# Transformer block: adaptive norms, gated linear attention, gMLP and MLP

A Trainium2 kernel in Tile, and a series of changes to it. Each change is traced through the code, then its result is given.

The kernel runs one transformer block over 1056 tokens, 1024 of a prompt and 32 of a sample, cut into blocks of 384, 384 and 288. Weight units of 1024 columns are loaded by DMA, `split` divides each, except the adaptive-norm units, into a float32r high part and a remainder, and the three products in `PASS` accumulate in PSUM. The pools `pa`, `pb` and `pd` follow one another for the input norm and part of gMLP, for the rest of gMLP, gated attention and block 0 of the output projection, and for the MLP and final norm. Python generators held by `Order` interleave these streams as the code is written, and `lambda` yields hold a stream back until counters such as `elem` or `normed` are high enough. The tensor engine issues in written order, while Tile orders the other engines, hands out slots per tag and adds the semaphores.

## The inputs

The reference program's inputs, by name, type and shape:

~~~text
x_prompt: float32 [1, 1024, 1024]
x_sample: float32 [1, 32, 1024]
state_gla: float32 [1, 1, 4, 64, 128]
c_prompt: float32 [1, 1024]
c_sample: float32 [1, 1024]
ln_in_g: float32 [1024]
ln_in_b: float32 [1024]
w_ada: float32 [1, 1024, 6144]
b_ada: float32 [1, 6144]
w_in: float32 [1, 1024, 2576]
w_gate2: float32 [1, 16, 256]
b_gate2: float32 [1, 256]
gla_norm_g: float32 [1, 128]
gmlp_ln_g: float32 [1, 512]
gmlp_ln_b: float32 [1, 512]
w_spatial: float32 [1, 4, 128, 128]
b_spatial: float32 [1, 4, 128]
w_o: float32 [1, 1024, 1024]
b_o: float32 [1, 1024]
ln1_g: float32 [1, 1024]
ln1_b: float32 [1, 1024]
w_up: float32 [1, 1024, 4096]
b_up: float32 [1, 4096]
w_down: float32 [1, 4096, 1024]
b_down: float32 [1, 1024]
ln2_g: float32 [1, 1024]
ln2_b: float32 [1, 1024]
~~~

## The kernel

This version passes the check below. Parts that the changes do not touch are left out, as marked.

~~~python
import math
from contextlib import ExitStack
import numpy as np
import concourse.bacc as _bacc
import concourse.bass as bass
import concourse.tile as tile
from concourse import mybir
from concourse.bass_utils import run_bass_kernel_spmd as _run
F32 = mybir.dt.float32
F32R = mybir.dt.float32r
U32 = mybir.dt.uint32
AF = mybir.ActivationFunctionType
ALU = mybir.AluOpType
AX = mybir.AxisListType
PSUM = bass.MemoryType.PSUM
DRAM = bass.MemoryType.DRAM
P = 128
D = 1024
T = 1056
KT = 8
ALPHA = 2.0 ** 0.25
LN_EPS = 1e-5
RMS_EPS = 1e-6
GCLAMP = -640.0
RSH = 2.0 ** -16
BLK = [(0, 384), (384, 384), (768, 288)]
WIN = [[(0, 128, 0), (128, 128, 0), (256, 128, 0)],
       [(0, 128, 0), (128, 128, 0), (256, 128, 0)],
       [(0, 128, 0), (128, 128, 0), (256, 32, 1)]]
SEG = [[(0, 384, 0)], [(0, 384, 0)], [(0, 256, 0), (256, 32, 1)]]
PV = {}
_o = 0
for _n, _w in (("c_p", 8), ("c_s", 8), ("b_ada", 48), ("ln_in_g", 8), ("ln_in_b", 8), ("b_o", 8),
               ("ln1_g", 8), ("ln1_b", 8), ("b_down", 8), ("b_up", 32), ("b_gate2", 2), ("gla_norm_g", 1)):
    PV[_n] = (_o, _w)
    _o += _w
NPV = _o
U_Q, U_K, U_R, U_ZU, U_V, U_ZV, U_O, U_UP, U_DN, U_ADA = 0, 2, 4, 8, 12, 16, 20, 28, 60, 92
NU = 92 + 48
class Order:
    def __init__(self):
        self.now = 0.0
        self.streams = []
    def add(self, gen, prio):
        s = [prio, self.now, gen, None]
        self.streams.append(s)
        self.streams.sort(key=lambda x: x[0])
        return s
    def run(self, until):
        while until in self.streams:
# ... lines 51 to 74 left out
def cost(n):
    return max(n / 2.4, 106.0) + 2.0
def build(tc, io):
    nc = tc.nc
    V, S, G, PE, DM = nc.vector, nc.scalar, nc.gpsimd, nc.tensor, nc.sync
    order = Order()
    ctx = ExitStack()
    with ctx:
        ctx.enter_context(tc.manual_schedule(engines={mybir.EngineType.PE}))
        cst = ctx.enter_context(tc.tile_pool(name="cst", bufs=1))
        actp = ctx.enter_context(tc.tile_pool(name="actp", bufs=1))
        dram = ctx.enter_context(tc.tile_pool(name="dram", bufs=1, space=DRAM))
        sm = ctx.enter_context(tc.tile_pool(name="sm", bufs=4))
        wp = ctx.enter_context(tc.tile_pool(name="wp", bufs=1))
        cur = {}
        bufs_of = {"t1": 2, "tmp": 2}
        def mm():
            return cur["ps"].tile([P, 512], F32, tag="mm", name="mm", bufs=cur["mm"])
        pv = cst.tile([P, NPV], F32, name="pv")
        DM.dma_start(pv, io["pv"])
        ident = cst.tile([P, P], F32, name="ident")
        DM.dma_start(ident, io["ident"])
        mhalf = cst.tile([P, 1], F32, name="mhalf")
        V.memset(mhalf, -0.5)
        def col(name, k, n=1):
            o = PV[name][0]
            return pv[:, o + k:o + k + n]
        def colb(ap, w):
            return ap.rearrange("p (k o) -> p k o", o=1).to_broadcast([P, w, 2])
        def bc2(name, k=0, w=None):
            w = w or PV[name][1]
            return colb(col(name, k, w), w)
        def split(hl, st):
            S.copy(hl[:, 0], st)
            V.tensor_tensor(hl[:, 1], st, hl[:, 0].bitcast(F32), ALU.subtract)
        class Units:
            def __init__(self, us):
                self.us, self.raw, self.hl, self.i = us, [], [], 0
            def ahead(self, nl, ns):
                while len(self.raw) < min(nl, len(self.us)) or len(self.hl) < min(ns, len(self.us)):
                    if len(self.raw) - len(self.hl) < 2 and len(self.raw) < min(nl, len(self.us)):
                        st = wp.tile([P, 1024], F32, tag="wst", name="wst", bufs=2)
                        DM.dma_start(st, io["w"][self.us[len(self.raw)]])
                        self.raw.append(st)
                    else:
                        hl = wp.tile([P, 2, 1024], F32R, tag="whl", name="whl", bufs=3)
                        split(hl, self.raw[len(self.hl)])
                        self.hl.append(hl)
            def get(self, u, n=1):
                assert self.us[self.i] == u, (self.us[self.i], u)
                r0 = self.i
                self.i += n
                self.ahead(r0 + 5, r0 + 3)
                return self.hl[r0:self.i] if n > 1 else self.hl[r0]
        sc = cst.tile([P, KT, 32], F32, name="sc")
# ... lines 130 to 132 left out
        mod = cst.tile([P, 48, 2], F32, name="mod")
        def ada_half(pt, h, units):
            for k in range(KT):
                g = k % 4
                PE.matmul(pt[32 * g:32 * g + 32, 256 * h:256 * h + 256], sc[:, k],
                          units[k // 4][:, 256 * (k % 4):256 * (k % 4) + 256],
                          start=(k < 4), stop=(k >= 4), tile_position=(0, 32 * g))
        def ada_ev(pt, pool, bufs):
            ev = pool.tile([P, 512], F32, tag="ge", name="adaev", bufs=bufs)
            V.tensor_copy(ev, pt)
            return ev
        def ada_fin(ev, t0s):
            tp = mm()
            for t in range(4):
                PE.transpose(tp[:, 128 * t:128 * t + 128], ev[:, 128 * t:128 * t + 128], ident)
            tv = tp.rearrange("p (t g c) -> p t c g", t=4, g=4)
            for h, t0 in enumerate(t0s):
                dst = mod[:, t0:t0 + 2, :]
                V.tensor_reduce(dst, tv[:, 2 * h:2 * h + 2, 0:2, :], AX.X, ALU.add)
                V.tensor_tensor(dst, dst, bc2("b_ada", t0, 2), ALU.add)
        def modc(c, k=0, w=8):
            return mod[:, 8 * c + k:8 * c + k + w, :]
        def vec(name):
            return cst.tile([P, KT, 2], F32, name=name)
        def row_stats(src, n):
            st = sm.tile([P, 2, 6], F32, tag="bst", name="bst")
            for i, s_ in enumerate(src):
                V.bn_stats(st[:n, i], s_)
            mv = sm.tile([P, 2], F32, tag="mv", name="mv")
            V.bn_aggr(mv[:n], st[:n, :len(src)])
            rs = sm.tile([P, 1], F32, tag="rs", name="rs")
            G.tensor_scalar(rs[:n], mv[:n, 1:2], LN_EPS, None, ALU.add)
            G.tensor_tensor(rs[:n], rs[:n], mhalf[:n], ALU.pow)
            nb = sm.tile([P, 1], F32, tag="nb", name="nb")
            V.tensor_scalar(nb[:n], mv[:n, 0:1], rs[:n], -1.0, ALU.mult, ALU.mult)
            return rs, nb
        def turn(tiles, b, k):
            pt = mm()
            for (off, n, _), t in zip(WIN[b], tiles):
                PE.transpose(pt[:, off:off + n], t[:n, 128 * k:128 * k + 128], ident[:n, :n])
            return pt
        def split_affine(dst, pt, k, b, av, cv, tmp):
            for off, n, c in SEG[b]:
                V.tensor_scalar(tmp[:, off:off + n], pt[:, off:off + n], av[:, k, c:c + 1], cv[:, k, c:c + 1],
                                ALU.mult, ALU.add)
            for off, n, c in SEG[b]:
                S.activation(dst[:, 0, k, off:off + n], pt[:, off:off + n], AF.Identity,
                             scale=av[:, k, c:c + 1], bias=cv[:, k, c:c + 1])
            n = BLK[b][1]
            G.tensor_tensor(dst[:, 1, k, :n], tmp[:, :n], dst[:, 0, k, :n].bitcast(F32), ALU.subtract)
        PASS = ((0, 0), (0, 1), (1, 0))
        def fm_mm(pt, hl, act, n, korder, done):
            ks = list(korder)
            for i, k in enumerate(ks):
                for j, (a, b_) in enumerate(PASS):
                    PE.matmul(pt[:, :n], hl[:, a, 128 * k:128 * k + 128], act[:, b_, k, :n],
                              start=(i == 0 and j == 0), stop=(i == 7 and j == 2))
                if i % 2 == 1:
                    if i == 7:
                        done(pt)
                    yield 6 * cost(n), 0
        def fm_tile(hl, act, n, done, korder=range(KT)):
            yield from fm_mm(mm(), hl, act, n, korder, done)
        def tm_part(pt, hls, act, off, n, width, ks):
            per = 1024 // width
            for k in ks:
                hl, kk = hls[k // per], k % per
                for j, (a, b_) in enumerate(PASS):
                    PE.matmul(pt[:n, :width], act[:, a, k, off:off + n],
                              hl[:, b_, width * kk:width * kk + width],
                              start=(k == 0 and j == 0), stop=(k == 7 and j == 2))
        hT = [actp.tile([P, 2, KT, BLK[b][1]], F32R, tag=f"act{b}", name=f"hT{b}") for b in range(3)]
        mix = [None] * 3
        base = dram.tile([KT, P, T], F32, name="base")
        def proj_act(u0, ms, func, pool, tag):
            for m in ms:
                hl = wu.get(u0 + m)
                for b in range(3):
                    n = BLK[b][1]
                    def done(pt):
                        if func == AF.Gelu:
                            ge = pool.tile([P, 384], F32, tag=tag, name="gu", bufs=bufs_of[tag])
                            S.activation(ge[:, :n], pt[:, :n], func)
                            V.tensor_tensor(mix[b][:, 4 + m], mix[b][:, 4 + m], ge[:, :n], ALU.mult)
                        else:
                            S.activation(mix[b][:, m], pt[:, :n], func)
                    yield from fm_tile(hl, hT[b], n, done)
        a1, c1 = vec("a1"), vec("c1")
        ag, ab = cst.tile([P, KT], F32, name="ag"), cst.tile([P, KT], F32, name="ab")
# ... lines 222 to 229 left out
        with tc.tile_pool(name="pa", bufs=1, reuse_waits="tile") as pa, \
                tc.tile_pool(name="psa", bufs=1, space=PSUM, reuse_waits="tile") as psa:
# ... lines 232 to 234 left out
            def loaded(key, nbytes):
                sent[0] = max(sent[0], order.now) + nbytes / 290.0
                at[key] = sent[0] + 3000.0
            def load_x(b, wi, t):
                off, n, _ = WIN[b][wi]
                s0 = BLK[b][0] + off
                DM.dma_start(t[:n], io["x"][s0:s0 + n])
                xs[b, wi] = t
                loaded(("x", b, wi), n * 4096)
            def x_tile():
                return pa.tile([P, D], F32, tag="x", name="x", bufs=5)
            def norm_x(b, wi):
                n, t = WIN[b][wi][1], xs[b, wi]
                rs, nb = row_stats([t[:n, 0:512], t[:n, 512:1024]], n)
                S.activation(t[:n], t[:n], AF.Identity, scale=rs[:n], bias=nb[:n])
            f0 = actp.tile([P, 3, 1024], F32, tag="fm0", name="st0")
            f1 = actp.tile([P, 3, 1024], F32, tag="fm1", name="st1")
            f2 = actp.tile([P, 2, 1024], F32, tag="fm2", name="st2")
            stage = [f0[:, i] for i in range(3)] + [f1[:, i] for i in range(3)] + [f2[:, i] for i in range(2)]
            for _ in range(3):
                t = wp.tile([P, 2, 1024], F32, tag="whl", name="wst2", bufs=3)
                stage += [t[:, 0], t[:, 1]]
            ua, zraw, zvw = [], [], []
            def load_ada(kp):
                r = []
                for i, (cb, j) in enumerate(((4 + kp, 0), (4 + kp, 1), (kp, 0), (kp, 1))):
                    if not stage:
                        f = actp.tile([P, 2, 1024], F32, tag="fm0", name="st3")
                        stage.extend([f[:, 0], f[:, 1]])
                    t = stage.pop(0)
                    DM.dma_start(t, io["w"][U_ADA + 2 * cb + j])
                    r.append(t)
                ua.append(r)
                loaded(("ada", kp), 4 * 524288)
            def load_zv(i):
                st = wp.tile([P, 1024], F32, tag="wst", name="wst", bufs=2)
                DM.dma_start(st, io["w"][U_ZV + i])
                zraw.append(st)
                loaded(("zv", i), 524288)
# ... lines 274 to 286 left out
            wsT = pa.tile([P, 4, 128], F32, name="wsT")
            DM.dma_start(wsT, io["wsT"])
            tril = pa.tile([P, 128], F32, name="tril")
            DM.dma_start(tril, io["trilT"])
            gl_g = pa.tile([P, 512], F32, name="gl_g")
            gl_b = pa.tile([P, 512], F32, name="gl_b")
            DM.dma_start(gl_g, io["gmlp_g"].to_broadcast([P, 512]))
            DM.dma_start(gl_b, io["gmlp_b"].to_broadcast([P, 512]))
            bsp = pa.tile([P, 4, 128], F32, name="bsp")
            DM.dma_start(bsp, io["b_sp"].to_broadcast([P, 512]).rearrange("p (g i) -> p g i", g=4))
            loaded("consts", 10 * 131072)
            def x_late():
                yield lambda: adak[0] >= 3
                for a_, b_ in (((1, 2), (2, 0)), ((2, 1), (2, 2))):
                    t = wp.tile([P, 2, 1024], F32, tag="whl", name="xw", bufs=3)
                    load_x(*a_, t[:, 0])
                    load_x(*b_, t[:, 1])
# ... lines 304 to 322 left out
            def x_rows():
                for b in range(3):
                    for wi in range(3):
                        yield lambda: ("x", b, wi) in at
                        yield at["x", b, wi]
                        norm_x(b, wi)
                        yield 0, 500
                        xn[b, wi] = 1
            def zv_split():
                for i in range(4):
                    yield at["zv", i]
                    hl = pa.tile([P, 2, 1024], F32R, tag="zvw", name="zvw", bufs=4)
                    split(hl, zraw[i])
                    zvw.append(hl)
                yield at["consts"]
                V.tensor_tensor(wsT, wsT, tril.rearrange("p (o i) -> p o i", o=1).to_broadcast([P, 4, 128]), ALU.mult)
            def to_h():
                for b in range(3):
# ... lines 341 to 344 left out
                    for k in range(KT):
                        yield lambda: adak[0] > k // 2
                        pt = turn([xs[b, wi] for wi in range(3)], b, k)
                        tmp = pa.tile([P, 384], F32, tag="t1", name="t1", bufs=2)
                        split_affine(hT[b], pt, k, b, a1, c1, tmp)
                        bs = pa.tile([P, 384], F32, tag="bs", name="bs", bufs=2)
# ... lines 351 to 355 left out
            def mix_tiles():
                if not mixed[0]:
                    mixed[0] = 1
                    mix[:] = [actp.tile([P, KT, BLK[b][1]], F32, tag=f"fm{b}", name=f"mix{b}") for b in range(3)]
            def zv_rows(pt, b, off, n, c):
                ge = pa.tile([P, 512], F32, tag="ge", name="ge", bufs=3)
                S.activation(ge[:n], pt[:n], AF.Gelu)
                rs, nb = row_stats([ge[:n]], n)
                V.tensor_scalar(ge[:n], ge[:n], rs[:n], nb[:n], ALU.mult, ALU.add)
                G.tensor_tensor(ge[:n], ge[:n], gl_g[:n], ALU.mult)
                V.tensor_tensor(ge[:n], ge[:n], gl_b[:n], ALU.add)
                if c:
                    DM.dma_start(io["v_s"], ge[:n])
                return ge
            def zv_mix(ge, b, off, n):
                mix_tiles()
                sp = mm()
                for g in range(4):
                    PE.matmul(sp[:, 128 * g:128 * g + n], ge[:n, 128 * g:128 * g + 128], wsT[:n, g, :n],
                              start=True, stop=True)
                V.tensor_tensor(mix[b][:, 4:8, off:off + n],
                                sp.rearrange("p (g i) -> p g i", g=4)[:, :, :n], bsp[:, :, :n], ALU.add)
            spat = [0]
            def zv_tail(pt, b, wi):
                off, n, c = WIN[b][wi]
                ge = zv_rows(pt, b, off, n, c)
                yield 0, 7000
                zv_mix(ge, b, off, n)
                yield 900, 0
                spat[0] += 1
            def zv_main():
# ... lines 387 to 405 left out
                yield lambda: spat[0] >= 7
                yield from proj_act(U_ZU, (0,), AF.Gelu, pa, "t1")
                yield lambda: spat[0] == 9
            def prefetch():
                yield lambda: hk[2] == 8
                wu.ahead(2, 2)
# ... lines 412 to 420 left out
        with tc.tile_pool(name="pb", bufs=1, reuse_waits="tile") as pb, \
                tc.tile_pool(name="psb", bufs=1, space=PSUM, reuse_waits="tile") as psb:
            cur["ps"], cur["mm"] = psb, 4
            wgl = pb.tile([P, KT, 16], F32, name="wgl")
            wg2 = pb.tile([96, 256], F32, name="wg2")
            wgr = pb.tile([P, KT, 32], F32R, name="wgr")
            msk = pb.tile([P, 4, 32], U32, name="msk")
            ones = pb.tile([P, P], F32, name="ones")
            cb_ = pb.tile([P, 3], F32, name="cb")
            glr = pb.tile([96, 384], F32, name="glr")
            att_t = [pb.tile([P, 2, 128], F32, name=f"att{i}") for i in range(2)]
            cmp_t = [pb.tile([P, 2, 32], F32, name=f"cmp{i}") for i in range(2)]
            DM.dma_start(wgl, io["w_glr"])
            DM.dma_start(wg2, io["w_g2"])
            DM.dma_start(msk, io["msk"])
            def consts_b():
                V.tensor_copy(wgr[:, :, 0:16], wgl)
                V.tensor_tensor(wgr[:, :, 16:32], wgl, wgr[:, :, 0:16].bitcast(F32), ALU.subtract)
                G.memset(ones, 1.0)
                G.memset(cb_[:, 0:1], 1.0)
                G.memset(cb_[:, 1:2], RMS_EPS * RSH)
                G.memset(cb_[:, 2:3], 0.5 * math.log(RSH))
                for t in att_t + cmp_t:
                    G.memset(t, 0.0)
            exp_set = []
            def act(*a, **k):
                with tc.issue_after(exp_set[0]):
                    S.activation(*a, **k)
            class Pair:
                def __init__(self, p):
                    self.p = p
                    self.q, self.k, self.v, self.b, self.dd = [], [], [], [], []
                    self.st = [pb.tile([P, 128], F32, name=f"st{p}{c}") for c in range(2)]
                    DM.dma_start(self.st[1], io["state"][128 * p:128 * p + 128])
                    self.elem = 0
                    self.out = 0
                    self.normed = 0
            prs = [Pair(0), Pair(1)]
            def tmp384(name):
                return pb.tile([P, 384], F32, tag="tmp", name=name, bufs=2)
            def proj_glr():
                for b in range(3):
                    n = BLK[b][1]
                    pt = mm()
                    for k in range(KT):
                        for j in range(2):
                            PE.matmul(pt[:32, :n], wgr[:, k], hT[b][:, j, k, :n], start=(k == 0 and j == 0),
                                      stop=(k == 7 and j == 1))
                    V.tensor_copy(glr[32 * b:32 * b + 32, :n], pt[:32, :n])
                    yield 16 * cost(n), 0
            def proj_qk(pr, which):
                lst = getattr(pr, which)
                hl = wu.get((U_Q if which == "q" else U_K) + pr.p)
                for b in range(3):
                    n = BLK[b][1]
                    if pr.p and b > 0:
                        yield lambda: prs[0].elem >= 3 * b
                    def done(pt):
                        t = pb.tile([P, 384], F32, tag=which, name=which, bufs=4)
                        if which == "q":
                            S.mul(t[:, :n], pt[:, :n], 0.125)
                        else:
                            S.copy(t[:, :n], pt[:, :n])
                        lst.append(t)
                    yield from fm_tile(hl, hT[b], n, done)
            def proj_v(pr):
                hls = wu.get(U_V + 2 * pr.p, 2)
                for b in range(3):
                    for wi, (off, n, c) in enumerate(WIN[b]):
# ... lines 490 to 492 left out
                        for ks in ((0, 1, 2, 3), (4, 5, 6, 7)):
                            tm_part(pt, hls, hT[b], off, n, 256, ks)
                            if ks[0]:
                                t = pb.tile([P, 256], F32, tag="v", name="v", bufs=9)
                                S.copy(t[:n], pt[:n, :256])
                                pr.v.append(t)
                            yield 12 * cost(256), 0
            def gate(pr):
                p = pr.p
                for b in range(3):
                    n = BLK[b][1]
                    yield lambda: prs[0].elem + prs[1].elem >= 3 * (3 * p + b - 1)
                    pt = mm()
                    r = slice(32 * b, 32 * b + 32)
                    PE.matmul(pt[:, :n], wg2[r, 128 * p:128 * p + 128], glr[r, :n], start=True, stop=True,
                              tile_position=(32 * b, 0))
                    e = tmp384("e")
                    bg = col("b_gate2", p)
                    S.activation(e[:, :n], pt[:, :n], AF.Abs, bias=bg)
                    act(e[:, :n], e[:, :n], AF.Exp, scale=-1.0)
                    act(e[:, :n], e[:, :n], AF.Ln, bias=cb_[:, 0:1])
                    g = tmp384("g")
                    V.tensor_scalar(g[:, :n], pt[:, :n], bg, 0.0, ALU.add, ALU.min)
                    V.tensor_tensor(g[:, :n], g[:, :n], e[:, :n], ALU.subtract)
                    bb = pb.tile([P, 384], F32, tag="b", name="b", bufs=4)
                    for off, w, _ in WIN[b]:
                        V.tensor_tensor_scan(bb[:, off:off + w], ones[:, :w], g[:, off:off + w], 0.0, ALU.mult, ALU.add)
                    dd = pb.tile([P, 2, 384], F32, tag="dd", name="dd", bufs=2)
                    gv = g[:, :n].rearrange("p (n s) -> p n s", s=4)
                    dv = [dd[:, i, :n].rearrange("p (n s) -> p n s", s=4) for i in range(2)]
                    V.tensor_scalar(g[:, :n], g[:, :n], GCLAMP, None, ALU.max)
                    G.tensor_tensor(dv[0][:, :, 1:2], gv[:, :, 1:2], gv[:, :, 1:2], ALU.subtract)
                    G.tensor_scalar(dv[0][:, :, 0:1], gv[:, :, 1:2], -1.0, None, ALU.mult)
                    G.tensor_scalar(dv[0][:, :, 2:3], gv[:, :, 2:3], 1.0, None, ALU.mult)
                    G.tensor_tensor(dv[0][:, :, 3:4], gv[:, :, 2:3], gv[:, :, 3:4], ALU.add)
                    G.tensor_scalar(dd[:, 1, :n], dd[:, 0, :n], -1.0, None, ALU.mult)
                    pr.b.append(bb)
                    pr.dd.append(dd)
                    yield 4 * cost(n), 0
            R16 = 1.0 / 16.0
            LV = (64, 32, 16, 8, 4)
            def elem(pr, b, wi):
                off, w, _ = WIN[b][wi]
                cs = slice(off, off + w)
                q, k, bb, dd = pr.q[b][:, cs], pr.k[b][:, cs], pr.b[b][:, cs], pr.dd[b][:, :, cs]
                l0 = 0 if w == 128 else 2
                z = pb.tile([P, 5, 128], F32, tag="z", name="z", bufs=2)
                x = pb.tile([P, 4, 128], F32, tag="xx", name="xx", bufs=2)
                el = pb.tile([P, 1], F32, tag="el", name="el", bufs=2)
                last = bb[:, w - 1:w]
                G.tensor_tensor(x[:, 2, :w], last.to_broadcast([P, w]), bb, ALU.subtract)
                zs = [z[:, i, :w].rearrange("p (n h s) -> p n h s", h=2, s=LV[i]) for i in range(5) if i >= l0]
                hv = lambda t, s: t.rearrange("p (n h s) -> p n h s", h=2, s=s)
                for i in range(l0, 5):
                    s = LV[i]
                    zz, bv, nn = zs[i - l0], hv(bb, s), w // (2 * s)
                    pvt = bv[:, :, 0, s - 1:s].to_broadcast([P, nn, s])
                    G.tensor_tensor(zz[:, :, 1], bv[:, :, 1], pvt, ALU.subtract)
                    G.tensor_tensor(zz[:, :, 0], pvt, bv[:, :, 0], ALU.subtract)
                act(x[:, 0:2, :w], dd, AF.Exp, scale=R16)
                act(x[:, 2, :w], x[:, 2, :w], AF.Exp, scale=R16)
                act(x[:, 3, :w], bb, AF.Exp, scale=R16)
                act(el, last, AF.Exp, scale=R16)
                act(z[:, l0:5, :w], z[:, l0:5, :w], AF.Exp, scale=R16)
                V.tensor_tensor(x[:, 0, :w], x[:, 0, :w], q, ALU.mult)
                V.tensor_tensor(x[:, 1, :w], x[:, 1, :w], k, ALU.mult)
                for i in range(l0, 5):
                    s = LV[i]
                    zz = zs[i - l0]
                    V.tensor_tensor(zz[:, :, 1], zz[:, :, 1], hv(q, s)[:, :, 1], ALU.mult)
                    V.tensor_tensor(zz[:, :, 0], zz[:, :, 0], hv(k, s)[:, :, 0], ALU.mult)
                G.tensor_tensor(x[:, 2, :w], x[:, 2, :w], k, ALU.mult)
                G.tensor_tensor(x[:, 3, :w], x[:, 3, :w], q, ALU.mult)
                pr.elem += 1
                return z, x, el
            wcount = [0]
            def gram(pr, b, wi, zx):
                off, w, c = WIN[b][wi]
                z, x, el = zx
                gw = wcount[0]
                wcount[0] += 1
                att, cmp = att_t[gw % 2], cmp_t[gw % 2]
                gt = psb.tile([P, 2, 512], F32, tag="g", name="gt", bufs=1)
                for hd in range(2):
                    r = slice(64 * hd, 64 * hd + 64)
                    for li in range(4):
                        kz, qz = (z[:, li + 2], z[:, li + 2]) if li < 3 else (x[:, 1], x[:, 0])
                        for g in range(w // 32):
                            cs = slice(32 * g, 32 * g + 32)
                            PE.matmul(gt[32 * g:32 * g + 32, hd, 32 * li:32 * li + 32], kz[r, cs], qz[r, cs],
                                      start=True, stop=True, tile_position=(64 * hd, 32 * g))
                    if w == 128:
                        PE.matmul(gt[0:64, hd, 128:192], z[r, 0, 0:64], z[r, 0, 64:128],
                                  start=True, stop=True, tile_position=(64 * hd, 0))
                        for g in range(2):
                            o2 = 64 * g
# ... lines 589 to 592 left out
                ks = pb.tile([P, 128], F32, tag="ks", name="ks", bufs=2)
# ... lines 594 to 602 left out
                for g in range(w // 32):
                    V.tensor_copy(att[32 * g:32 * g + 32, :, 32 * g:32 * g + 32], cmp[32 * g:32 * g + 32])
                return att, ks
            def outp(pr, b, wi, zx, ak, o):
                off, w, c = WIN[b][wi]
                z, x, el = zx
                att, ks = ak
                vt = pr.v[3 * b + wi]
# ... lines 611 to 613 left out
                for hd in range(2):
                    PE.matmul(ds[64 * hd:64 * hd + 64, :128], ks[:w, 64 * hd:64 * hd + 64],
                              vt[:w, 128 * hd:128 * hd + 128], start=True, stop=True, tile_position=(0, 64 * hd))
                for hd in range(2):
                    ov = o[hd][:, off:off + w]
                    r = slice(64 * hd, 64 * hd + 64)
                    if not first:
                        PE.matmul(ov, st[r], x[r, 3, :w], start=True, stop=False, tile_position=(64 * hd, 0))
                    PE.matmul(ov, vt[:w, 128 * hd:128 * hd + 128], att[:w, hd, :w], start=first, stop=True)
                if first:
                    V.tensor_copy(st, ds[:, :128])
                else:
                    V.scalar_tensor_tensor(st, st, el, ds[:, :128], ALU.mult, ALU.add)
                if c == 1 or (b == 2 and wi == 1):
                    DM.dma_start(io["st_s" if c else "st_p"][128 * pr.p:128 * pr.p + 128], st)
                pr.out += 1
            def gla_norm(pr, b, obs):
                n = BLK[b][1]
                sqs = []
                for hd in range(2):
                    sq = pb.tile([P, 384], F32, tag="sq", name="sq", bufs=3)
                    S.activation(sq[:, :n], obs[hd][:, :n], AF.Square)
                    sqs.append(sq)
                yield 0, 1500
                for hd in range(2):
                    ob, sq = obs[hd], sqs[hd]
                    ms = mm()
                    PE.matmul(ms[:, :n], ones, sq[:, :n], start=True, stop=True)
                    act(sq[:, :n], ms[:, :n], AF.Ln, scale=RSH / 128, bias=cb_[:, 1:2])
                    act(sq[:, :n], sq[:, :n], AF.Exp, scale=-0.5, bias=cb_[:, 2:3])
                    mx = mix[b][:, 2 * pr.p + hd]
                    nw = pb.tile([P, 384], F32, tag="sq", name="nw", bufs=3)
                    V.scalar_tensor_tensor(nw[:, :n], ms[:, :n], 128 * RMS_EPS, sq[:, :n], ALU.add, ALU.mult)
                    V.tensor_tensor(nw[:, :n], nw[:, :n], sq[:, :n], ALU.mult)
                    G.tensor_tensor(mx, mx, sq[:, :n], ALU.mult)
                    V.tensor_scalar(nw[:, :n], nw[:, :n], -0.5 / 128, 1.5, ALU.mult, ALU.add)
                    G.tensor_tensor(mx, mx, nw[:, :n], ALU.mult)
                    V.scalar_tensor_tensor(mx, ob[:, :n], col("gla_norm_g", 0), mx, ALU.mult, ALU.mult)
                    yield 4 * cost(n), 0
                yield 0, 2000
                pr.normed += 1
            def gla(pr):
                nxt = None
                for b in range(3):
                    o = [psb.tile([P, 512], F32, tag="o", name="o", bufs=2) for _ in range(2)]
                    for wi in range(3):
                        if nxt is None:
                            yield lambda: len(pr.v) >= 1 and len(pr.dd) >= 1 and len(pr.q) >= 1
                            nxt = elem(pr, 0, 0)
                            yield 0, 4000
# ... lines 664 to 668 left out
                        if j < 9:
                            yield lambda: len(pr.dd) > j // 3 and len(pr.q) > j // 3 and len(pr.v) > j
                            nxt = elem(pr, j // 3, j % 3)
                        yield 0, 2500
                        outp(pr, b, wi, zx, ak, o)
                        if wi == 2:
                            n = BLK[b][1]
                            obs = []
                            for hd in range(2):
                                ob = pb.tile([P, 384], F32, tag="ob", name="ob", bufs=2)
# ... lines 679 to 684 left out
            def ada_stream():
                for i in range(8):
                    cb = (8, 10, 16, 18, 12, 14, 20, 22)[i]
                    pt = mm()
                    for h in range(2):
                        us = []
                        for j in range(2):
                            t = pb.tile([P, 1024], F32, tag="wad", name="wad", bufs=2)
# ... lines 693 to 704 left out
            ag1 = cst.tile([P, KT], F32, name="ag1")
            def mod_vectors():
                V.tensor_scalar(G1, modc(2), 1.0, None, ALU.add)
                V.tensor_tensor(gb1, G1, bc2("b_o"), ALU.mult)
                V.scalar_tensor_tensor(a2, modc(4), 1.0, bc2("ln1_g"), ALU.add, ALU.mult)
                V.scalar_tensor_tensor(c2, modc(4), 1.0, bc2("ln1_b"), ALU.add, ALU.mult)
                V.tensor_tensor(c2, c2, modc(3), ALU.add)
                V.tensor_scalar(G2, modc(5), 1.0, None, ALU.add)
                V.tensor_tensor(c3, G2, bc2("b_down"), ALU.mult)
                V.scalar_tensor_tensor(c3, bc2("ln1_b"), ALPHA, c3, ALU.mult, ALU.add)
                V.tensor_scalar(ag1, col("ln1_g", 0, 8), ALPHA, None, ALU.mult)
            mhl, y = [None] * 3, [None] * 3
            KO = (4, 5, 6, 7, 0, 1, 2, 3)
            def mix_split(b):
                yield lambda: prs[1].normed > b
                t = actp.tile([P, 2, KT, BLK[b][1]], F32R, tag=f"act{b}", name=f"mhl{b}")
                for k in KO:
                    S.copy(t[:, 0, k], mix[b][:, k])
                    V.tensor_tensor(t[:, 1, k], mix[b][:, k], t[:, 0, k].bitcast(F32), ALU.subtract)
                    yield 0, 500
                mhl[b] = t
                y[b] = actp.tile([P, KT, BLK[b][1]], F32, tag=f"fm{b}", name=f"y{b}")
            def out_proj(b, pool):
                yield lambda: mhl[b] is not None
                s0, n = BLK[b]
                for m in range(KT):
                    hl = wu.get(U_O + m)
                    bt = pool.tile([P, 384], F32, tag="tmp", name="bt", bufs=bufs_of["tmp"])
                    DM.dma_start(bt[:, :n], base[m, :, s0:s0 + n])
                    def done(pt):
                        for off, w, c in SEG[b]:
                            S.activation(y[b][:, m, off:off + w], pt[:, off:off + w], AF.Identity,
                                         scale=G1[:, m, c:c + 1], bias=gb1[:, m, c:c + 1])
                        G.tensor_tensor(y[b][:, m], y[b][:, m], bt[:, :n], ALU.add)
                    yield from fm_tile(hl, mhl[b], n, done, KO)
            def main_b():
                yield from proj_act(U_ZU, (1, 2, 3), AF.Gelu, pb, "tmp")
                consts_b()
                yield from proj_act(U_R, range(4), AF.Silu, pb, "tmp")
                exp_set.append(tc.keep_in_program_order(S.preload_act_table_set("natural_log_exp_and_others")).ins)
                yield from proj_glr()
                order.add(gate(prs[0]), 1)
                yield from proj_qk(prs[0], "k")
# ... lines 748 to 757 left out
                for b in range(3):
                    order.add(mix_split(b), 4)
                yield from out_proj(0, pb)
                yield lambda: mhl[2] is not None
            m = order.add(main_b(), 6)
            order.add(ada_stream(), 5)
            order.run(m)
        with tc.tile_pool(name="pd", bufs=1, reuse_waits="tile") as pd, \
                tc.tile_pool(name="psd", bufs=1, space=PSUM, reuse_waits="tile") as psd:
            cur["ps"], cur["mm"] = psd, 8
            bufs_of["tmp"] = 3
            h2, acc = [None] * 3, [None] * 3
            def to_rows(src, off, n):
                pts = []
                for hf in range(2):
                    pt = mm()
                    for kk in range(4):
                        PE.transpose(pt[:n, 128 * kk:128 * kk + 128], src[:, 4 * hf + kk, off:off + n], ident)
                    pts.append(pt)
                rs, nb = row_stats([pt[:n] for pt in pts], n)
                t = pd.tile([P, D], F32, tag="row", name="row", bufs=4)
                for hf in range(2):
                    S.activation(t[:n, 512 * hf:512 * hf + 512], pts[hf][:n], AF.Identity, scale=rs[:n], bias=nb[:n])
                return t
            def norm1(b):
                tl = []
                for off, n, _ in WIN[b]:
                    tl.append(to_rows(y[b], off, n))
                    yield 900, 3000
                yield 0, 2500
                h2b = actp.tile([P, 2, KT, BLK[b][1]], F32R, tag=f"act{b}", name=f"h2{b}")
                accb = actp.tile([P, KT, BLK[b][1]], F32, tag=f"fm{b}", name=f"acc{b}")
                for k in range(KT):
                    pt = turn(tl, b, k)
                    tmp = pd.tile([P, 384], F32, tag="tmp", name="t2", bufs=3)
                    split_affine(h2b, pt, k, b, a2, c2, tmp)
                    for off, w, c in SEG[b]:
                        V.tensor_scalar(accb[:, k, off:off + w], pt[:, off:off + w], ag1[:, k:k + 1],
# ... lines 796 to 799 left out
            def up_tile(hl, m, f, b):
                s0, n = BLK[b]
                def done(pt):
                    t = pd.tile([P, 384], F32, tag="tmp", name="rl", bufs=3)
                    S.activation(t[:, :n], pt[:, :n], AF.Relu, bias=col("b_up", m))
                    V.tensor_tensor(t[:, :n], t[:, :n], t[:, :n], ALU.mult)
                    S.copy(f[:, 0, s0:s0 + n], t[:, :n])
                    V.tensor_tensor(f[:, 1, s0:s0 + n], t[:, :n], f[:, 0, s0:s0 + n].bitcast(F32), ALU.subtract)
                yield lambda: h2[b] is not None
                yield from fm_tile(hl, h2[b], n, done)
            def new_f():
                return pd.tile([P, 2, T], F32R, tag="f", name="f", bufs=6)
            def up(m, fs):
                hl = wu.get(U_UP + m)
                f = new_f()
                for b in range(3):
                    yield from up_tile(hl, m, f, b)
                fs.append(f)
# ... lines 818 to 834 left out
            def norm2(b):
                for off, n, c in WIN[b]:
                    t = to_rows(acc[b], off, n)
                    V.tensor_tensor(t[:n], t[:n], rows["g"][:n], ALU.mult)
                    G.tensor_tensor(t[:n], t[:n], rows["b"][:n], ALU.add)
                    s0 = BLK[b][0] + off
                    DM.dma_start(io["y_s"] if c else io["y_p"][s0:s0 + n], t[:n])
                    yield 900, 1000
            def main_d():
# ... lines 844 to 858 left out
                for g in range(7):
# ... lines 860 to 867 left out
                    if g == 5:
                        for n in "gb":
                            rows[n] = pd.tile([P, D], F32, tag="row", name="l2" + n, bufs=4)
# ... lines 871 to 879 left out
def _np(a):
    return np.asarray(a)
def _units(i):
    w_in, w_o = _np(i["w_in"])[0], _np(i["w_o"])[0]
    w_up, w_dn, w_ada = _np(i["w_up"])[0], _np(i["w_down"])[0], _np(i["w_ada"])[0]
    def fm(w):
        m = w.shape[1] // 128
        return w.reshape(8, 128, m, 128).transpose(2, 1, 0, 3).reshape(m, 128, 1024)
    def tm(w, width):
        j, per = w.shape[1] // width, 1024 // width
        return w.reshape(8 // per, per, 128, j, width).transpose(3, 0, 2, 1, 4).reshape(-1, 128, 1024)
    parts = [fm(w_in[:, 0:256]), fm(w_in[:, 256:512]), fm(w_in[:, 1024:1536]), fm(w_in[:, 1552:2064]),
             tm(w_in[:, 512:1024], 256), tm(w_in[:, 2064:2576], 512), fm(w_o), fm(w_up),
             w_dn.reshape(8, 4, 128, 4, 2, 128).transpose(0, 3, 2, 4, 1, 5).reshape(32, 128, 1024),
             tm(w_ada, 256)]
    return np.ascontiguousarray(np.concatenate(parts, 0))
def _pv(i):
    cols = []
    for n, (_, w) in PV.items():
        a = _np(i[{"c_p": "c_prompt", "c_s": "c_sample"}.get(n, n)]).reshape(w, 128)
        cols.append(a.T)
    return np.ascontiguousarray(np.concatenate(cols, 1))
def _masks():
    j = np.arange(128)[:, None] % 32
    t = np.arange(32)[None, :]
    m = np.zeros((128, 4, 32), np.uint32)
    for li, s in enumerate((16, 8, 4)):
        m[:, li] = (j // (2 * s) == t // (2 * s)) & (j % (2 * s) < s) & (t % (2 * s) >= s)
    m[:, 3] = (j // 4 == t // 4) & (j <= t)
    return m
def kernel(**i):
    f = lambda a: np.ascontiguousarray(a)
    w_in = _np(i["w_in"])[0]
    wg2 = _np(i["w_gate2"])[0]
    ins = {
        "x": f(np.concatenate([_np(i["x_prompt"])[0], _np(i["x_sample"])[0]], 0)),
        "w": _units(i),
        "pv": _pv(i),
        "ident": np.eye(128, dtype=np.float32),
        "w_glr": f(w_in[:, 1536:1552].reshape(8, 128, 16).transpose(1, 0, 2)),
        "w_g2": f(np.concatenate([wg2] * 6, 0)),
        "gmlp_g": f(_np(i["gmlp_ln_g"])),
        "gmlp_b": f(_np(i["gmlp_ln_b"])),
        "b_sp": f(_np(i["b_spatial"]).reshape(1, 512)),
        "wsT": f(_np(i["w_spatial"])[0].transpose(2, 0, 1)),
        "trilT": f(np.triu(np.ones((128, 128), np.float32))),
        "msk": _masks(),
        "state": f(_np(i["state_gla"]).reshape(256, 128)),
# ... lines 928 to 933 left out
    for n, a in ins.items():
        arrays[f"in_{n}_dram"] = a
        io[n] = nc.dram_tensor(f"in_{n}_dram", a.shape, mybir.dt.from_np(a.dtype), kind="ExternalInput").ap()
    for k, (n, s) in enumerate(outs.items()):
        io[n] = nc.dram_tensor(f"out_{k}_dram", s, F32, kind="ExternalOutput").ap()
    with tile.TileContext(nc, schedule_with_timeline_sim=True) as tc:
        build(tc, io)
    r = _run(nc, [arrays], core_ids=[0])
    g = [r.results[0][f"out_{k}_dram"] for k in range(len(outs))]
    return (g[0].reshape(1, 1024, D), g[1].reshape(1, 32, D), g[2].reshape(1, 1, 4, 64, 128),
            g[3].reshape(1, 1, 4, 64, 128), g[4].reshape(1, 1, 32, 512))
~~~

## The check

Each version is built for the chip and then run in the instruction-level simulator with its race detector on. The run must end, and the outputs must be finite and agree with the reference within bounds. A version can fail by a data race (a PSUM bank conflict among them), a semaphore race, a deadlock, NaN or inf, wrong values, a read of memory that it has not written, or a refusal by the build. The simulator fills memory that was never written with NaN and refuses most reads of bytes that still belong to an earlier tile. Tile gives a tile its slot at its first write; tiles of one tag take their slots in the order in which the code first writes them, while other ready work may be reordered; a deadlock over slots is found when the kernel is built.

## Change 1, to the kernel above

This one passes the check and is taken as given; a later change starts from it.

~~~diff
--- before.py
+++ after.py
@@ -80,7 +80,7 @@
     order = Order()
     ctx = ExitStack()
     with ctx:
-        ctx.enter_context(tc.manual_schedule(engines={mybir.EngineType.PE}))
+        ctx.enter_context(tc.manual_schedule())
         cst = ctx.enter_context(tc.tile_pool(name="cst", bufs=1))
         actp = ctx.enter_context(tc.tile_pool(name="actp", bufs=1))
         dram = ctx.enter_context(tc.tile_pool(name="dram", bufs=1, space=DRAM))
@@ -442,10 +442,6 @@
                 G.memset(cb_[:, 2:3], 0.5 * math.log(RSH))
                 for t in att_t + cmp_t:
                     G.memset(t, 0.0)
-            exp_set = []
-            def act(*a, **k):
-                with tc.issue_after(exp_set[0]):
-                    S.activation(*a, **k)
             class Pair:
                 def __init__(self, p):
                     self.p = p
@@ -509,8 +505,8 @@
                     e = tmp384("e")
                     bg = col("b_gate2", p)
                     S.activation(e[:, :n], pt[:, :n], AF.Abs, bias=bg)
-                    act(e[:, :n], e[:, :n], AF.Exp, scale=-1.0)
-                    act(e[:, :n], e[:, :n], AF.Ln, bias=cb_[:, 0:1])
+                    S.activation(e[:, :n], e[:, :n], AF.Exp, scale=-1.0)
+                    S.activation(e[:, :n], e[:, :n], AF.Ln, bias=cb_[:, 0:1])
                     g = tmp384("g")
                     V.tensor_scalar(g[:, :n], pt[:, :n], bg, 0.0, ALU.add, ALU.min)
                     V.tensor_tensor(g[:, :n], g[:, :n], e[:, :n], ALU.subtract)
@@ -549,11 +545,11 @@
                     pvt = bv[:, :, 0, s - 1:s].to_broadcast([P, nn, s])
                     G.tensor_tensor(zz[:, :, 1], bv[:, :, 1], pvt, ALU.subtract)
                     G.tensor_tensor(zz[:, :, 0], pvt, bv[:, :, 0], ALU.subtract)
-                act(x[:, 0:2, :w], dd, AF.Exp, scale=R16)
-                act(x[:, 2, :w], x[:, 2, :w], AF.Exp, scale=R16)
-                act(x[:, 3, :w], bb, AF.Exp, scale=R16)
-                act(el, last, AF.Exp, scale=R16)
-                act(z[:, l0:5, :w], z[:, l0:5, :w], AF.Exp, scale=R16)
+                S.activation(x[:, 0:2, :w], dd, AF.Exp, scale=R16)
+                S.activation(x[:, 2, :w], x[:, 2, :w], AF.Exp, scale=R16)
+                S.activation(x[:, 3, :w], bb, AF.Exp, scale=R16)
+                S.activation(el, last, AF.Exp, scale=R16)
+                S.activation(z[:, l0:5, :w], z[:, l0:5, :w], AF.Exp, scale=R16)
                 V.tensor_tensor(x[:, 0, :w], x[:, 0, :w], q, ALU.mult)
                 V.tensor_tensor(x[:, 1, :w], x[:, 1, :w], k, ALU.mult)
                 for i in range(l0, 5):
@@ -639,8 +635,8 @@
                     ob, sq = obs[hd], sqs[hd]
                     ms = mm()
                     PE.matmul(ms[:, :n], ones, sq[:, :n], start=True, stop=True)
-                    act(sq[:, :n], ms[:, :n], AF.Ln, scale=RSH / 128, bias=cb_[:, 1:2])
-                    act(sq[:, :n], sq[:, :n], AF.Exp, scale=-0.5, bias=cb_[:, 2:3])
+                    S.activation(sq[:, :n], ms[:, :n], AF.Ln, scale=RSH / 128, bias=cb_[:, 1:2])
+                    S.activation(sq[:, :n], sq[:, :n], AF.Exp, scale=-0.5, bias=cb_[:, 2:3])
                     mx = mix[b][:, 2 * pr.p + hd]
                     nw = pb.tile([P, 384], F32, tag="sq", name="nw", bufs=3)
                     V.scalar_tensor_tensor(nw[:, :n], ms[:, :n], 128 * RMS_EPS, sq[:, :n], ALU.add, ALU.mult)
@@ -741,7 +737,7 @@
                 yield from proj_act(U_ZU, (1, 2, 3), AF.Gelu, pb, "tmp")
                 consts_b()
                 yield from proj_act(U_R, range(4), AF.Silu, pb, "tmp")
-                exp_set.append(tc.keep_in_program_order(S.preload_act_table_set("natural_log_exp_and_others")).ins)
+                S.preload_act_table_set("natural_log_exp_and_others")
                 yield from proj_glr()
                 order.add(gate(prs[0]), 1)
                 yield from proj_qk(prs[0], "k")
~~~

## Change 2, on top of change 1

This one passes the check and is taken as given; a later change starts from it.

~~~diff
--- before.py
+++ after.py
@@ -932,7 +932,7 @@
         io[n] = nc.dram_tensor(f"in_{n}_dram", a.shape, mybir.dt.from_np(a.dtype), kind="ExternalInput").ap()
     for k, (n, s) in enumerate(outs.items()):
         io[n] = nc.dram_tensor(f"out_{k}_dram", s, F32, kind="ExternalOutput").ap()
-    with tile.TileContext(nc, schedule_with_timeline_sim=True) as tc:
+    with tile.TileContext(nc) as tc:
         build(tc, io)
     r = _run(nc, [arrays], core_ids=[0])
     g = [r.results[0][f"out_{k}_dram"] for k in range(len(outs))]
~~~

## Change 3, to the kernel above

~~~diff
--- before.py
+++ after.py
@@ -631,7 +631,7 @@
                 n = BLK[b][1]
                 sqs = []
                 for hd in range(2):
-                    sq = pb.tile([P, 384], F32, tag="sq", name="sq", bufs=3)
+                    sq = tmp384("sq")
                     S.activation(sq[:, :n], obs[hd][:, :n], AF.Square)
                     sqs.append(sq)
                 yield 0, 1500
@@ -639,10 +639,10 @@
                     ob, sq = obs[hd], sqs[hd]
                     ms = mm()
                     PE.matmul(ms[:, :n], ones, sq[:, :n], start=True, stop=True)
-                    act(sq[:, :n], ms[:, :n], AF.Ln, scale=RSH / 128, bias=cb_[:, 1:2])
-                    act(sq[:, :n], sq[:, :n], AF.Exp, scale=-0.5, bias=cb_[:, 2:3])
+                    S.activation(sq[:, :n], ms[:, :n], AF.Ln, scale=RSH / 128, bias=cb_[:, 1:2])
+                    S.activation(sq[:, :n], sq[:, :n], AF.Exp, scale=-0.5, bias=cb_[:, 2:3])
                     mx = mix[b][:, 2 * pr.p + hd]
-                    nw = pb.tile([P, 384], F32, tag="sq", name="nw", bufs=3)
+                    nw = tmp384("nw")
                     V.scalar_tensor_tensor(nw[:, :n], ms[:, :n], 128 * RMS_EPS, sq[:, :n], ALU.add, ALU.mult)
                     V.tensor_tensor(nw[:, :n], nw[:, :n], sq[:, :n], ALU.mult)
                     G.tensor_tensor(mx, mx, sq[:, :n], ALU.mult)
~~~

The change moves `sq` and `nw` in `gla_norm` from the three-slot tag `sq` to the two-slot tag `tmp`, and issues that function's `Ln` and `Exp` without `tc.issue_after`. Two things are to be checked: whether a `tmp` slot can become free for the first write of `nw` in each head, and whether `Ln` and `Exp` run with a table set that holds them.

`tmp384` passes `bufs=2`, so tag `tmp` has two slots. `gla_norm` first writes `sq` for head 0 and `sq` for head 1 by two `AF.Square` activations, which fills both. `gla_norm`'s next tiles of the tag, in written order, are head 0's `nw` and then head 1's `nw`. The first write of `nw` is `V.scalar_tensor_tensor(nw[:, :n], ms[:, :n], 128 * RMS_EPS, sq[:, :n], ALU.add, ALU.mult)`.

Head 0's `sq` cannot be given back before that write, because the write reads it. Head 1's `sq` is read by the first write of head 1's `nw`, even if its matmul, `Ln` and `Exp` run early. That `nw` gets a slot only after head 0's `nw`. So head 0's `nw` waits for an `sq`, the remaining `sq` waits for head 1's `nw`, and head 1's `nw` waits for head 0's. The circle is closed over two slots.

The table set is no second fault: the Trainium skill's page "ScalarE: Activation LUTs" says that the back end puts a load before every activation that needs one.

Verdict: it deadlocks.

Result: the version deadlocked.

~~~text
DeadlockException: Deadlock detected!
Tile mhl0_4583 (needed by I-4584, InstTensorCopy from kernel.py::722) is waiting for a slot of tag 'act0' of pool 'actp' (bufs=1); all of that tag's slots are held by hT0_82.
Tile mhl1_4938 (needed by I-4939, InstTensorCopy from kernel.py::722) is waiting for a slot of tag 'act1' of pool 'actp' (bufs=1); all of that tag's slots are held by hT1_83.
Tile mhl2_5155 (needed by I-5156, InstTensorCopy from kernel.py::722) is waiting for a slot of tag 'act2' of pool 'actp' (bufs=1); all of that tag's slots are held by hT2_84.
Tile nw_2955 (needed by I-2956, InstTensorScalarPtr from kernel.py::646) is waiting for a slot of tag 'tmp' of pool 'pb' (bufs=2); all of that tag's slots are held by sq_2891, sq_2893.
[cut]
~~~

## Change 4, on top of change 2

~~~diff
--- before.py
+++ after.py
@@ -87,7 +87,7 @@
         sm = ctx.enter_context(tc.tile_pool(name="sm", bufs=4))
         wp = ctx.enter_context(tc.tile_pool(name="wp", bufs=1))
         cur = {}
-        bufs_of = {"t1": 2, "tmp": 2}
+        bufs_of = {"t1": 2, "tmp": 3}
         def mm():
             return cur["ps"].tile([P, 512], F32, tag="mm", name="mm", bufs=cur["mm"])
         pv = cst.tile([P, NPV], F32, name="pv")
@@ -422,12 +422,12 @@
                 tc.tile_pool(name="psb", bufs=1, space=PSUM, reuse_waits="tile") as psb:
             cur["ps"], cur["mm"] = psb, 4
             wgl = pb.tile([P, KT, 16], F32, name="wgl")
-            wg2 = pb.tile([96, 256], F32, name="wg2")
+            wg2 = pb.tile([32, 256], F32, name="wg2")
             wgr = pb.tile([P, KT, 32], F32R, name="wgr")
             msk = pb.tile([P, 4, 32], U32, name="msk")
             ones = pb.tile([P, P], F32, name="ones")
             cb_ = pb.tile([P, 3], F32, name="cb")
-            glr = pb.tile([96, 384], F32, name="glr")
+            glr = [pb.tile([32, BLK[b][1]], F32, name=f"glr{b}") for b in range(3)]
             att_t = [pb.tile([P, 2, 128], F32, name=f"att{i}") for i in range(2)]
             cmp_t = [pb.tile([P, 2, 32], F32, name=f"cmp{i}") for i in range(2)]
             DM.dma_start(wgl, io["w_glr"])
@@ -453,7 +453,7 @@
                     self.normed = 0
             prs = [Pair(0), Pair(1)]
             def tmp384(name):
-                return pb.tile([P, 384], F32, tag="tmp", name=name, bufs=2)
+                return pb.tile([P, 384], F32, tag="tmp", name=name, bufs=3)
             def proj_glr():
                 for b in range(3):
                     n = BLK[b][1]
@@ -462,7 +462,7 @@
                         for j in range(2):
                             PE.matmul(pt[:32, :n], wgr[:, k], hT[b][:, j, k, :n], start=(k == 0 and j == 0),
                                       stop=(k == 7 and j == 1))
-                    V.tensor_copy(glr[32 * b:32 * b + 32, :n], pt[:32, :n])
+                    V.tensor_copy(glr[b], pt[:32, :n])
                     yield 16 * cost(n), 0
             def proj_qk(pr, which):
                 lst = getattr(pr, which)
@@ -499,9 +499,7 @@
                     n = BLK[b][1]
                     yield lambda: prs[0].elem + prs[1].elem >= 3 * (3 * p + b - 1)
                     pt = mm()
-                    r = slice(32 * b, 32 * b + 32)
-                    PE.matmul(pt[:, :n], wg2[r, 128 * p:128 * p + 128], glr[r, :n], start=True, stop=True,
-                              tile_position=(32 * b, 0))
+                    PE.matmul(pt[:, :n], wg2[:, 128 * p:128 * p + 128], glr[b], start=True, stop=True)
                     e = tmp384("e")
                     bg = col("b_gate2", p)
                     S.activation(e[:, :n], pt[:, :n], AF.Abs, bias=bg)
@@ -627,7 +625,7 @@
                 n = BLK[b][1]
                 sqs = []
                 for hd in range(2):
-                    sq = pb.tile([P, 384], F32, tag="sq", name="sq", bufs=3)
+                    sq = tmp384("sq")
                     S.activation(sq[:, :n], obs[hd][:, :n], AF.Square)
                     sqs.append(sq)
                 yield 0, 1500
@@ -638,7 +636,7 @@
                     S.activation(sq[:, :n], ms[:, :n], AF.Ln, scale=RSH / 128, bias=cb_[:, 1:2])
                     S.activation(sq[:, :n], sq[:, :n], AF.Exp, scale=-0.5, bias=cb_[:, 2:3])
                     mx = mix[b][:, 2 * pr.p + hd]
-                    nw = pb.tile([P, 384], F32, tag="sq", name="nw", bufs=3)
+                    nw = tmp384("nw")
                     V.scalar_tensor_tensor(nw[:, :n], ms[:, :n], 128 * RMS_EPS, sq[:, :n], ALU.add, ALU.mult)
                     V.tensor_tensor(nw[:, :n], nw[:, :n], sq[:, :n], ALU.mult)
                     G.tensor_tensor(mx, mx, sq[:, :n], ALU.mult)
@@ -725,7 +723,7 @@
                 s0, n = BLK[b]
                 for m in range(KT):
                     hl = wu.get(U_O + m)
-                    bt = pool.tile([P, 384], F32, tag="tmp", name="bt", bufs=bufs_of["tmp"])
+                    bt = pool.tile([P, 384], F32, tag="tmp", name="bt", bufs=3)
                     DM.dma_start(bt[:, :n], base[m, :, s0:s0 + n])
                     def done(pt):
                         for off, w, c in SEG[b]:
@@ -761,7 +759,6 @@
         with tc.tile_pool(name="pd", bufs=1, reuse_waits="tile") as pd, \
                 tc.tile_pool(name="psd", bufs=1, space=PSUM, reuse_waits="tile") as psd:
             cur["ps"], cur["mm"] = psd, 8
-            bufs_of["tmp"] = 3
             h2, acc = [None] * 3, [None] * 3
             def to_rows(src, off, n):
                 pts = []
@@ -913,7 +910,7 @@
         "pv": _pv(i),
         "ident": np.eye(128, dtype=np.float32),
         "w_glr": f(w_in[:, 1536:1552].reshape(8, 128, 16).transpose(1, 0, 2)),
-        "w_g2": f(np.concatenate([wg2] * 6, 0)),
+        "w_g2": f(np.concatenate([wg2, wg2], 0)),
         "gmlp_g": f(_np(i["gmlp_ln_g"])),
         "gmlp_b": f(_np(i["gmlp_ln_b"])),
         "b_sp": f(_np(i["b_spatial"]).reshape(1, 512)),
~~~

The change gives tag `tmp` three slots and moves `sq` and `nw` into it, and replaces the 96-row `glr` and `wg2` by 32-row tiles, one `glr` per block. Two things are to be checked: whether three `tmp` slots serve `sq`, `nw`, `e`, `g` and `bt` in the written order, and whether `wg2`, `glr[b]` and host `w_g2` agree in rows and partitions.

Tag `tmp` has three slots. `main_b` enters `out_proj(0, pb)` after `mix_split(0)` has seen `prs[1].normed > b`, which `gla_norm(prs[1], 0)` makes true, so `gla_norm(prs[1], 1)` can still be unwritten. `out_proj` loads `bt`; `fm_mm` then pauses after every second k, and `done`, which reads `bt`, is written only after the eighth. In those pauses `gla_norm` can write its two `sq` tiles, which makes three of three slots, and then head 0's `nw`, the fourth tile.

The first write of `nw` itself reads head 0's `sq`. Head 1's `sq` is read by head 1's operations, written later. `bt` is freed by `G.tensor_tensor(y[b][:, m], y[b][:, m], bt[:, :n], ALU.add)`. GpSimd issues as written, and `G.tensor_tensor(mx, mx, nw[:, :n], ALU.mult)` stands earlier. So `nw` waits for `bt`, `bt` for GpSimd, and GpSimd for `nw`.

The gate operands agree: two 16-row copies fill the 32 rows of `wg2`, and `glr[b]` takes `pt[:32, :n]`, both from partition 0. The slot circle alone stops the build.

Verdict: it deadlocks.

Result: the version deadlocked.

~~~text
DeadlockException: Deadlock detected!
Tile wst_4867 (needed by I-4868, InstDMACopy from kernel.py::117) is waiting for a slot of tag 'wst' (without tag= or offset=, a tile's tag is its name) of pool 'wp' (bufs=2); all of that tag's slots are held by wst_4701, wst_4706.
Tile nw_4799 (needed by I-4800, InstTensorScalarPtr from kernel.py::640) is waiting for a slot of tag 'tmp' of pool 'pb' (bufs=3); all of that tag's slots are held by bt_4708, sq_4735, sq_4737.
Tile mm_4878 (needed by I-4879, InstMatmult from kernel.py::609) is waiting for a slot of tag 'mm' (without tag= or offset=, a tile's tag is its name) of pool 'psb' (bufs=4); all of that tag's slots are held by mm_4710, mm_4795, mm_4806, mm_4871.
If the tiles on a line above must be live at the same time, raise bufs= for their tag or give some of them another tag.
[cut]
~~~

## Change 5, to the kernel above

~~~diff
--- before.py
+++ after.py
@@ -509,8 +509,8 @@
                     e = tmp384("e")
                     bg = col("b_gate2", p)
                     S.activation(e[:, :n], pt[:, :n], AF.Abs, bias=bg)
-                    act(e[:, :n], e[:, :n], AF.Exp, scale=-1.0)
-                    act(e[:, :n], e[:, :n], AF.Ln, bias=cb_[:, 0:1])
+                    S.activation(e[:, :n], e[:, :n], AF.Exp, scale=-1.0)
+                    S.activation(e[:, :n], e[:, :n], AF.Ln, bias=cb_[:, 0:1])
                     g = tmp384("g")
                     V.tensor_scalar(g[:, :n], pt[:, :n], bg, 0.0, ALU.add, ALU.min)
                     V.tensor_tensor(g[:, :n], g[:, :n], e[:, :n], ALU.subtract)
~~~

The change issues the `Exp` and `Ln` activations of `gate` directly through `S.activation`, without the `tc.issue_after(exp_set[0])` edge that `act` adds. Two things are to be checked: whether both activations still run with a table set that holds their functions wherever the scheduler places them around the preload, and whether the `tmp` slots of `e` and `g` are released in an order the tensor engine's fixed order allows.

The preload of `natural_log_exp_and_others` stays in place, and `exp_set` still serves the `act` calls of `elem` and `gla_norm`. `gate` reads `pt`, the product of `wg2` and `glr`, and without the edge nothing orders its first `Exp` and `Ln` behind the preload on ACT. The Trainium skill's page "ScalarE: Activation LUTs" states that a back-end pass puts a load before every activation that needs one. A different placement can therefore cost a table switch of about 2.7 µs, but each function meets a set that holds it.

Tag `tmp` has two slots, and `gate` takes one for `e` and then one for `g`. `e` is written by `AF.Abs`, rewritten in place by `Exp` and `Ln`, and last read by `V.tensor_tensor(g[:, :n], g[:, :n], e[:, :n], ALU.subtract)`. `g` is read by the scan, clamped in place, and last read by the GpSimd operations that fill `dd[:, 0]`. The one PE instruction in `gate` is the matmul into `pt`, which precedes them all and takes no `tmp` slot. All later accesses to `e` and `g` are on ACT, DVE and GpSimd, and a removed edge adds no wait to them.

Verdict: it passes the check.

Result: the version passed the check.
